# A change to a kernel

A Trainium2 kernel in Tile for eight cores. Each change is traced through the code before it is run; then its result is given, and at the end why.

## The inputs

From the reference program:

~~~python
D_MODEL = 1024
BATCH = 1
SEQ = 512
DEPTH = 1
GRID_W = 64
CTX_LEN = 256
CONV_DIM = D_MODEL
CONV_WIDTH = 31
MLSTM_HEADS = 4
MLSTM_DIM = 2 * D_MODEL
MLSTM_HEAD_DIM = MLSTM_DIM // MLSTM_HEADS
QK_CONV_WIDTH = 5
CHUNK = 128
D_FF = 4 * D_MODEL
N_MOD = 6
EPS = 1e-6
M_INIT = -1e30
IN_SIZES = (CONV_DIM, CONV_DIM, MLSTM_DIM, MLSTM_DIM, MLSTM_DIM, MLSTM_DIM, 4 * MLSTM_HEADS, D_MODEL, D_MODEL)
IN_DIM = sum(IN_SIZES)
IN_SPLITS = tuple(sum(IN_SIZES[:i + 1]) for i in range(len(IN_SIZES) - 1))
kernel_name = 'hybrid_conformer_mlstm_prefix_dit'
_first_inputs = setup_float32
_narrow_inputs = setup_float32
~~~

The reference program's inputs, by name, type and shape, before any split over the cores:

~~~text
x: bfloat16 [1, 512, 1024]
c: bfloat16 [1, 1024]
ctx: bfloat16 [1, 256, 1024]
c_ctx: bfloat16 [1024]
w_mod: bfloat16 [1, 1024, 6144]
b_mod: bfloat16 [1, 6144]
norm1_g: bfloat16 [1, 1024]
w_in: bfloat16 [1, 1024, 12304]
mlstm_gate_b: bfloat16 [1, 16]
qk_conv_w: bfloat16 [1, 5, 4096]
conv_dw_w: bfloat16 [1, 31, 1024]
conv_ln_g: bfloat16 [1, 1024]
conv_ln_b: bfloat16 [1, 1024]
w_conv_out: bfloat16 [1, 1024, 1024]
mlstm_norm_g: bfloat16 [1, 2048]
w_mlstm_out: bfloat16 [1, 2048, 1024]
w_out: bfloat16 [1, 1024, 1024]
norm2_g: bfloat16 [1, 1024]
w_ff1: bfloat16 [1, 1024, 4096]
w_ff2: bfloat16 [1, 4096, 1024]
final_g: bfloat16 [1024]
~~~

## The kernel

This version passes the check below.

~~~python
import concourse.bass as bass
from concourse import mybir
from concourse.libnrt import TRN2_NUM_CORES_PER_NODE as NODE
from concourse.libnrt import PhysicalAddress, get_dma_mask_from_physical, logical_to_physical_core_id
from concourse.replica_groups import get_hbm_peer
BF = mybir.dt.bfloat16
I32 = mybir.dt.int32
POOL = mybir.EngineType.Pool
F32 = mybir.dt.float32
ALU = mybir.AluOpType
ACTF = mybir.ActivationFunctionType
G8 = [list(range(8))]
NEG = -1.0e30
EPS = 1e-6
def input_shard_spec():
    return {
        "w_ff1": (None, None, ("core_a", "core_b", "hbm")),
        "w_ff2": (None, ("core_a", "core_b", "hbm"), None),
    }
def kernel(tc, ins, outs):
    nc = tc.nc
    pid = nc.partition_id()
    hd = pid // 2
    jh = pid % 2
    w_in = ins["w_in"][0, :, :]
    V, S, P = nc.vector, nc.scalar, nc.tensor
    def kview(ap):
        return ap.rearrange("(k p) n -> p k n", p=128)
    sb = tc.tile_pool(name="sb", bufs=1)
    psp = tc.tile_pool(name="ps", bufs=8, space=bass.MemoryType.PSUM)
    with sb as sb, psp as psp, tc.manual_schedule(engines={mybir.EngineType.PE, mybir.EngineType.DVE, mybir.EngineType.Activation, mybir.EngineType.SP, POOL}):
        uid = [0]
        def T(shape, dt=BF, name=None, tag=None):
            uid[0] += 1
            return sb.tile(shape, dt, name=f"{name or 't'}_{uid[0]}", tag=tag or name)
        def PS(shape, dt=F32):
            uid[0] += 1
            return psp.tile(shape, dt, name=f"ps_{uid[0]}", tag="ps")
        dma = nc.sync.dma_start
        def after(ins, on):
            tc.add_manual_dep(ins.ins, on.ins.name, mybir.DependencyInfo(mybir.DependencyClass.Sync, mybir.DependencyReason.DATA), reason="load behind exchange")
        def rsqrt_steps(dst, src, scale, shape, nm):
            v = T(shape, F32, nm + "_v")
            y = T(shape, F32, nm + "_y")
            a = T(shape, F32, nm + "_a")
            V.tensor_scalar(v[:], src, scale, EPS, ALU.mult, ALU.add)
            yield
            vi, yi = v[:].bitcast(I32), y[:].bitcast(I32)
            V.tensor_scalar(yi, vi, -0.5, float(0x5F3759DF), ALU.mult, ALU.add)
            for it in range(2):
                yield
                V.scalar_tensor_tensor(a[:], y[:], -0.5, y[:], ALU.mult, ALU.mult)
                yield
                V.tensor_tensor(a[:], a[:], v[:], ALU.mult)
                yield
                V.scalar_tensor_tensor(dst if it == 1 else y[:], a[:], 1.5, y[:], ALU.add, ALU.mult)
        def rsqrt(dst, src, scale):
            S.activation(dst, src, ACTF.Sqrt, scale=scale, bias=epst[0:dst.shape[0]])
            V.reciprocal(dst, dst)
        def table(func):
            S.activation(warm[:], warm[:], func)
        adma = nc.scalar.dma_start
        rowsA = T([16, 128], BF, "rowsA")
        rowsN = T([16, 128], BF, "rowsN")
        dma(out=rowsA[0:8, :], in_=ins["c"][0, :].rearrange("(k p) -> k p", p=128))
        adma(out=rowsA[8:16, :], in_=ins["c_ctx"][:].rearrange("(k p) -> k p", p=128))
        adma(out=rowsN[0:8, :], in_=ins["norm1_g"][0, :].rearrange("(k p) -> k p", p=128))
        xall = T([128, 6, 1024], BF, "xall")
        xv = ins["x"][0, :, :].rearrange("(i p) n -> p i n", p=128)
        dma(out=xall[:, 2:4, :], in_=xv[:, 0:2, :])
        wm1 = T([128, 8, 256], BF, "wm1")
        dma(out=wm1[:], in_=kview(ins["w_mod"][0, :, bass.ds(pid * 256, 256)]))
        dma(out=rowsN[8:10, :], in_=ins["b_mod"][0, bass.ds(pid * 256, 256)].rearrange("(k p) -> k p", p=128))
        dma(out=xall[:, 4, :], in_=xv[:, 2, :])
        dma(out=xall[:, 5, :], in_=xv[:, 3, :])
        own = pid * 256
        peer = hd * 512 + (1 - jh) * 256
        wk = T([128, 8, 256], BF, "wk")
        wkv = kview(w_in[:, bass.ds(own + 4096, 256)])
        dma(out=wk[:, 0:4, :], in_=wkv[:, 0:4, :])
        ones_bf = T([128, 128], BF, "ones_bf")
        nc.gpsimd.memset(ones_bf[:], 1.0)
        idb = T([128, 128], BF, "idb")
        nc.gpsimd.affine_select(idb[:], ones_bf[:], [[-1, 128]], ALU.is_equal, 0.0, base=0, channel_multiplier=1)
        warm = T([128, 1], F32, "warm")
        V.memset(warm[:], 0.0)
        epst = T([128, 1], F32, "epst")
        V.memset(epst[:], EPS)
        S.activation(warm[:], warm[:], ACTF.Exp)
        rowsB = T([128, 128], BF, "rowsB")
        nc.gpsimd.memset(rowsB[:], 0.0)
        idf = T([128, 128], F32, "idf")
        jf = T([128, 128], F32, "jf")
        onesf = T([128, 128], F32, "onesf")
        triU = T([128, 128], F32, "triU")
        triL = T([128, 128], F32, "triL")
        V.memset(onesf[:], 1.0)
        nc.gpsimd.affine_select(idf[:], onesf[:], [[-1, 128]], ALU.is_equal, 0.0, base=0, channel_multiplier=1)
        LAT = 258
        hT = T([128, 8, 772], BF, "hT")
        V.memset(hT[:, :, 256:258], 0.0)
        V.memset(hT[:, :, 770:772], 0.0)
        kpre = T([128, 2, 774], BF, "kpre")
        V.memset(kpre[:], 0.0)
        zerosf = T([128, 896], BF, "zerosf", tag="D")
        V.memset(zerosf[:], 80.0)
        pwu = PS([128, 512])
        def spin(ps, n):
            for _ in range(n):
                P.matmul(ps, ones_bf[:], kpre[:, 0, 0:512], start=True, stop=True, skip_group_check=True)
        spin(pwu[:], 2)
        pA = PS([128, 16], BF)
        P.transpose(pA[:], rowsA[:], idb[0:16, 0:16])
        spin(pwu[:], 9)
        vc = T([128, 16], F32, "vc")
        V.tensor_copy(vc[:], pA[:])
        ct = T([128, 16], F32, "ct")
        S.activation(ct[:], vc[:], ACTF.Exp, scale=-1.0)
        table(ACTF.Sqrt)
        V.tensor_scalar(ct[:], ct[:], 1.0e30, 1.0, ALU.min, ALU.add)
        V.reciprocal(ct[:], ct[:])
        csil = T([128, 8, 2], BF, "csil")
        V.tensor_tensor(csil[:], ct[:].rearrange("p (v k) -> p k v", v=2), vc[:].rearrange("p (v k) -> p k v", v=2), ALU.mult)
        pA2 = PS([128, 10], BF)
        P.transpose(pA2[:], rowsN[0:10, :], idb[0:10, 0:10])
        pm1 = PS([128, 2, 2])
        for i in range(2):
            for k in range(8):
                P.matmul(pm1[:, i, :], wm1[:, k, i * 128:(i + 1) * 128], csil[:, k, :], start=(k == 0), stop=(k == 7))
        ss = T([128, 6], F32, "ss")
        rr = T([128, 6], F32, "rr")
        dgx = T([128, 6, 128], BF, "dgx")
        def square(i, on_dve):
            junk = T([128, 1024], BF, f"junk{i}", tag=("nM", "mb")[int(on_dve)])
            if on_dve:
                V.scalar_tensor_tensor(junk[:], xall[:, i, :], 1.0, xall[:, i, :], ALU.mult, ALU.mult, accum_out=ss[:, i:i + 1])
            else:
                S.activation(junk[:], xall[:, i, :], ACTF.Square, accum_out=ss[:, i:i + 1])
        def diag(b, n):
            rsqrt(rr[:, b:b + n], ss[:, b:b + n], 1.0 / 1024)
            for i in range(b, b + n):
                V.tensor_scalar(dgx[:, i, :], idb[:], rr[:, i:i + 1], None, ALU.mult)
        square(2, False)
        square(3, True)
        diag(2, 2)
        vA = T([128, 10], F32, "vA")
        V.tensor_copy(vA[:], pA2[:])
        m1s = T([128, 2, 2], F32, "m1s")
        V.tensor_tensor(m1s[:], pm1[:], vA[:, 8:10].unsqueeze(2).to_broadcast([128, 2, 2]), ALU.add)
        m1r = T([128, 8, 4], F32, "m1r")
        with tc.collective(replica_groups=G8, shared_outs=[m1r[:]], sems=1) as cc:
            (rs,) = cc.sems
            cc.remote_dma_broadcast_einops(m1r[:], m1s[:].rearrange("p a b -> p (a b)"), remote_sem=rs, repeat="R p f -> S p R f")
            cc.wait_inc(rs, 16, acquire=[m1r[:]])
        mod1 = cc.last_trigger
        after(dma(out=wk[:, 4:8, :], in_=wkv[:, 4:8, :]), mod1)
        after(dma(out=xall[:, 0:2, :], in_=ins["ctx"][0, :, :].rearrange("(i p) n -> p i n", p=128)), mod1)
        wv = T([128, 8, 256], BF, "wv")
        after(dma(out=wv[:], in_=kview(w_in[:, bass.ds(own + 6144, 256)])), mod1)
        wg16 = T([128, 8, 16], BF, "wg16")
        dma(out=wg16[:], in_=kview(w_in[:, 10240:10256]))
        gb16 = T([128, 16], BF, "gb16")
        dma(out=gb16[:], in_=ins["mlstm_gate_b"][0:1, :].to_broadcast([128, 16]))
        rowsQ = T([15, 256], BF, "rowsQ")
        for r0, c0 in ((0, own + 2048), (5, own), (10, peer)):
            dma(out=rowsQ[r0:r0 + 5, :], in_=ins["qk_conv_w"][0, :, bass.ds(c0, 256)])
        wq = T([128, 8, 512], BF, "wq")
        after(dma(out=wq[:, :, 0:256], in_=kview(w_in[:, bass.ds(own + 2048, 256)])), mod1)
        after(dma(out=wq[:, :, 256:512], in_=kview(w_in[:, bass.ds(peer + 2048, 256)])), mod1)
        wm2 = T([128, 8, 512], BF, "wm2")
        after(dma(out=wm2[:], in_=kview(ins["w_mod"][0, :, bass.ds(2048 + pid * 512, 512)])), mod1)
        dma(out=rowsB[0:31, :], in_=ins["conv_dw_w"][0, :, bass.ds(pid * 128, 128)])
        for r0, nm in ((64, "norm2_g"), (72, "conv_ln_g"), (80, "conv_ln_b")):
            dma(out=rowsB[r0:r0 + 8, :], in_=ins[nm][0, :].rearrange("(k p) -> k p", p=128))
        dma(out=rowsB[88:96, :], in_=ins["final_g"][:].rearrange("(k p) -> k p", p=128))
        dma(out=rowsB[96:98, :], in_=ins["mlstm_norm_g"][0, bass.ds(own, 256)].rearrange("(k p) -> k p", p=128))
        dma(out=rowsB[98:100, :], in_=ins["mlstm_norm_g"][0, bass.ds(peer, 256)].rearrange("(k p) -> k p", p=128))
        dma(out=rowsB[100:104, :], in_=ins["b_mod"][0, bass.ds(2048 + pid * 512, 512)].rearrange("(k p) -> k p", p=128))
        w01 = T([128, 8, 256], BF, "w01")
        w7 = T([128, 8, 128], BF, "w7")
        w8 = T([128, 8, 128], BF, "w8")
        wo = T([128, 8, 512], BF, "wo")
        for a, c0 in ((0, 1024), (128, 0)):
            after(dma(out=w01[:, :, a:a + 128], in_=kview(w_in[:, bass.ds(c0 + pid * 128, 128)])), mod1)
        late = []
        late.append(dma(out=wo[:, :, 0:256], in_=kview(w_in[:, bass.ds(own + 8192, 256)])))
        late.append(dma(out=wo[:, :, 256:512], in_=kview(w_in[:, bass.ds(peer + 8192, 256)])))
        for w_, c0 in ((w7, 10256), (w8, 11280)):
            late.append(dma(out=w_[:], in_=kview(w_in[:, bass.ds(c0 + pid * 128, 128)])))
        xo = T([64, 1024], BF, "xo")
        for j in range(2):
            late.append(dma(out=xo[j * 32:(j + 1) * 32, :], in_=ins["x"][0, bass.ds(pid * 32 + j * 256, 32), :]))
        for d_ in late:
            after(d_, mod1)
        nc.gpsimd.affine_select(triU[:], onesf[:], [[1, 128]], ALU.is_ge, 0.0, base=0, channel_multiplier=-1)
        nc.gpsimd.affine_select(triL[:], onesf[:], [[-1, 128]], ALU.is_ge, 0.0, base=0, channel_multiplier=1)
        nc.gpsimd.affine_select(jf[:], onesf[:], [[1, 128]], ALU.is_equal, 0.0, base=-127, channel_multiplier=1)
        perm1 = T([128, 16, 8], BF, "perm1")
        nc.gpsimd.tensor_copy(perm1[:], idb[:].rearrange("p (r n) -> p n r", n=16))
        perm2 = T([128, 8, 16], BF, "perm2")
        nc.gpsimd.tensor_copy(perm2[:], idb[:].rearrange("p (n r) -> p r n", r=8))
        idm2 = T([128, 64], BF, "idm2")
        nc.gpsimd.tensor_tensor(idm2[:], idb[:, 0:64], idb[:, 64:128], ALU.add)
        idm = T([128, 32], BF, "idm")
        nc.gpsimd.tensor_tensor(idm[:], idm2[:, 0:32], idm2[:, 32:64], ALU.add)
        tapid = T([31, 48], BF, "tapid")
        nc.gpsimd.affine_select(tapid[:], ones_bf[0:31, 0:48], [[-1, 48]], ALU.is_equal, 0.0, base=4, channel_multiplier=1)
        mA = m1r[:].rearrange("p r (i v) -> p (r i) v", v=2)
        gsc = T([128, 8, 2], F32, "gsc")
        shf = T([128, 8, 2], F32, "shf")
        def modulate(dst, src, k, v, on_dve):
            if on_dve:
                V.tensor_scalar(dst, src, gsc[:, k, v:v + 1], shf[:, k, v:v + 1], ALU.mult, ALU.add)
            else:
                S.activation(dst, src, ACTF.Identity, bias=shf[:, k, v:v + 1], scale=gsc[:, k, v:v + 1])
        square(4, False)
        s5 = T([128, 2], F32, "s5")
        j5 = T([128, 2, 512], BF, "j5", tag="mb")
        V.scalar_tensor_tensor(j5[:, 0, :], xall[:, 5, 0:512], 1.0, xall[:, 5, 0:512], ALU.mult, ALU.mult, accum_out=s5[:, 0:1])
        S.activation(j5[:, 1, :], xall[:, 5, 512:1024], ACTF.Square, accum_out=s5[:, 1:2])
        V.tensor_tensor(ss[:, 5:6], s5[:, 0:1], s5[:, 1:2], ALU.add)
        diag(4, 2)
        V.scalar_tensor_tensor(gsc[:], mA[:, 8:16, :], 1.0, vA[:, 0:8].unsqueeze(2).to_broadcast([128, 8, 2]), ALU.add, ALU.mult)
        V.tensor_copy(shf[:], mA[:, 0:8, :])
        pts = [PS([128, 512]) for _ in range(8)]
        for b in range(2):
            for k in range(8):
                for q in (2 * b, 2 * b + 1):
                    P.matmul(pts[k][:, q * 128:(q + 1) * 128], xall[:, 2 + q, k * 128:(k + 1) * 128], dgx[:, 2 + q, :], start=True, stop=True, skip_group_check=True)
        for k in range(8):
            modulate(hT[:, k, LAT:LAT + 512], pts[k][:], k, 0, k % 2 == 0)
        def ctx_part():
            for kk in range(4):
                pt = PS([128, 2, 256])
                for k in (2 * kk, 2 * kk + 1):
                    for q in range(2):
                        P.matmul(pt[:, k % 2, q * 128:(q + 1) * 128], xall[:, q, k * 128:(k + 1) * 128], dgx[:, q, :], start=True, stop=True, skip_group_check=True)
                for k in (2 * kk, 2 * kk + 1):
                    modulate(hT[:, k, 0:256], pt[:, k % 2, :], k, 1, k % 2 == 1)
        def scol(st):
            return st * 128 if st < 2 else LAT + (st - 2) * 128
        def proj(ps, w, c0, rhs_of):
            for k in range(8):
                P.matmul(ps, w[:, k, c0:c0 + 128], rhs_of(k), start=(k == 0), stop=(k == 7))
        lat = lambda k: hT[:, k, LAT:LAT + 512]
        gt = {}
        def gates():
            gps = PS([128, 6, 16])
            for st in range(6):
                for k in range(8):
                    P.matmul(gps[:, st, :], hT[:, k, scol(st):scol(st) + 128], wg16[:, k, :], start=(k == 0), stop=(k == 7))
            gall = T([128, 6, 16], F32, "gall")
            V.tensor_tensor(gall[:], gps[:], gb16[:].unsqueeze(1).to_broadcast([128, 6, 16]), ALU.add)
            g4 = T([128, 4, 6], F32, "g4")
            V.tensor_copy(g4[:].rearrange("p g s -> p s g").unsqueeze(3), gall[:].rearrange("p s (g h) -> p s g h", h=4)[:, :, :, bass.ds(hd, 1)])
            gi = T([128, 2, 2, 6], F32, "gi")
            V.tensor_copy(gi[:, :, 0, :], g4[:, 0:2, :])
            V.tensor_copy(gi[:, :, 1, 0:2], g4[:, 2:4, 1::-1])
            V.tensor_copy(gi[:, :, 1, 2:6], g4[:, 2:4, 5:1:-1])
            icol, fcol = gi[:, 0, :, :], gi[:, 1, :, :]
            fab = T([128, 2, 6], F32, "fab")
            S.activation(fab[:], fcol, ACTF.Abs)
            S.activation(fab[:], fab[:], ACTF.Exp, scale=-1.0)
            S.activation(fab[:], fab[:], ACTF.Ln, bias=1.0)
            yield
            lf = T([128, 2, 6], F32, "lf")
            V.scalar_tensor_tensor(lf[:], fcol, 0.0, fab[:], ALU.min, ALU.subtract)
            ex = T([128, 2, 6], F32, "ex")
            V.memset(ex[:, :, 0:1], 0.0)
            for d in range(2):
                V.tensor_tensor_scan(ex[:, d, 1:6], onesf[:, 0:5], lf[:, d, 0:5], 0.0, ALU.mult, ALU.add)
            yield
            Fps = PS([128, 2, 6])
            P.matmul(Fps[:].rearrange("p d n -> p (d n)"), onesf[:], ex[:].rearrange("p d n -> p (d n)"), start=True, stop=False, skip_group_check=True)
            for d in range(2):
                P.matmul(Fps[:, d, :], (triU, triL)[d][:], lf[:, d, :], start=False, stop=True, skip_group_check=True)
            AF = T([128, 2, 44], F32, "AF")
            V.memset(AF[:], 0.0)
            for d in range(2):
                V.tensor_tensor(AF[:, d, 6 * d:6 * d + 6], icol[:, d, :], Fps[:, d, :], ALU.subtract)
                V.tensor_copy(AF[:, d, 32 + 6 * d:38 + 6 * d], Fps[:, d, :])
            yield
            r12 = T([12, 2, 128], F32, "r12")
            pr = PS([44, 128])
            P.matmul(pr[:], AF[:, 0, :], idf[:], start=True, stop=False)
            P.matmul(pr[:], AF[:, 1, :], jf[:], start=False, stop=True)
            for kd in range(2):
                V.tensor_copy(r12[:, kd, :], pr[32 * kd:32 * kd + 12, :])
            sc12 = T([12, 128], F32, "sc12")
            V.tensor_tensor_scan(sc12[:], r12[:, 0, :], r12[:, 0, :], NEG, ALU.max, ALU.max)
            yield
            ptm = PS([1, 12])
            P.matmul(ptm[:], sc12[:, 127:128], idf[0:12, 0:12], start=True, stop=True)
            crf = T([1, 12], F32, "crf")
            negr = T([1, 5], F32, "negr")
            V.memset(negr[:], NEG)
            V.memset(crf[:], NEG)
            for d in range(2):
                V.tensor_tensor_scan(crf[:, 6 * d + 1:6 * d + 6], ptm[:, 6 * d:6 * d + 5], negr[:], NEG, ALU.max, ALU.max)
            yield
            pcr = PS([12, 1])
            P.matmul(pcr[:], crf[:], onesf[0:1, 0:1], start=True, stop=True)
            crc = T([12, 1], F32, "crc")
            V.tensor_copy(crc[:], pcr[:])
            Mr = T([12, 128], BF, "Mr")
            V.tensor_scalar(Mr[:], sc12[:], crc[:], -1.0, ALU.max, ALU.mult)
            m12 = T([12, 2, 128], F32, "m12")
            V.tensor_tensor(m12[:, 0, :], r12[:, 1, :], Mr[:], ALU.subtract)
            V.tensor_copy(m12[:, 1, :], m12[:, 0, ::-1])
            sel = T([12, 4, 128], BF, "sel")
            selc = T([12, 4], F32, "selc")
            for i in range(2):
                V.tensor_copy(selc[:, i:i + 1], idf[0:12, bass.ds(jh * 2 + (2 + i), 1)])
                V.tensor_copy(selc[:, 2 + i:3 + i], idf[0:12, bass.ds((11 - i) - jh * 2, 1)])
            V.tensor_copy(sel[:], selc[:].unsqueeze(2).to_broadcast([12, 4, 128]))
            yield
            nM = T([128, 2, 256], F32, "nM")
            pb = PS([128, 4, 128])
            for q in range(4):
                P.matmul(pb[:, q, :], sel[:, q, :], Mr[:], start=True, stop=True)
            V.tensor_copy(nM[:, 0, :], pb[:, 0:2, :].rearrange("p a b -> p (a b)"))
            for i in range(2):
                V.tensor_copy(nM[:, 1, i * 128:(i + 1) * 128], pb[:, 2 + i, ::-1])
            pmc = PS([128, 4])
            for d in range(2):
                P.matmul(pmc[:, 2 * d:2 * d + 2], m12[:, d, :], selc[:, 2 * d:2 * d + 2], start=True, stop=True)
            emr = T([128, 4], F32, "emr")
            S.activation(emr[:], pmc[:], ACTF.Exp, scale=-1.0)
            gt["emr"] = emr
            gt["W"] = []
            for d in range(2):
                yield
                D = T([128, 6, 256], F32, f"D{d}", tag=("D", "wm2")[d])
                W = T([128, 6, 256], BF, f"W{d}")
                for st in range(6):
                    pos = st if d == 0 else (1, 0, 5, 4, 3, 2)[st]
                    a_ = AF[:, d, 6 * d + pos:6 * d + pos + 1]
                    if st < 2:
                        V.tensor_scalar(D[:, st, :], nM[:, d, :], a_, None, ALU.add)
                    else:
                        cap = capF if d == 0 else capB
                        V.scalar_tensor_tensor(D[:, st, :], nM[:, d, :], a_,
                                               cap[:, bass.ds(jh * 256 + (384 - 128 * (st - 2)), 256)], ALU.add, ALU.min)
                yield
                S.activation(W[:], D[:], ACTF.Exp)
                gt["W"].append(W)
            yield
        gg = gates()
        step = lambda: next(gg, None)
        kTo = T([128, 2, 768], BF, "kTo")
        kTp = T([128, 2, 768], BF, "kTp")
        vto = T([128, 6, 256], BF, "vto")
        vtp = T([128, 6, 256], BF, "vtp")
        def conv_silu(dst, n, wbase, src_of):
            pp = PS([128, 512])
            for m in range(5):
                P.matmul(pp[:, 0:n], dgqk[:, wbase[0], wbase[1] + m, :], src_of(m - 2), start=(m == 0), stop=(m == 4))
            th = T([128, 512], BF, "th", tag=f"th{uid[0] % 3}")
            S.activation(th[:, 0:n], pp[:, 0:n], ACTF.Tanh, scale=0.5)
            return V.scalar_tensor_tensor(dst, th[:, 0:n], 1.0, pp[:, 0:n], ALU.add, ALU.mult)
        def vproj(st):
            pv = PS([128, 256])
            for k in range(8):
                P.matmul(pv[:], hT[:, k, scol(st):scol(st) + 128], wv[:, k, :], start=(k == 0), stop=(k == 7))
            if st % 2:
                V.tensor_copy(vto[:, st, :], pv[:])
            else:
                S.copy(vto[:, st, :], pv[:])
        pls = [PS([128, 512]) for _ in range(2)]
        for k in range(8):
            for c in range(2):
                P.matmul(pls[c][:], wk[:, k, c * 128:(c + 1) * 128], lat(k), start=(k == 0), stop=(k == 7))
        square(0, False)
        square(1, True)
        diag(0, 2)
        S.copy(kpre[:, 0, 260:772], pls[0][:])
        V.tensor_copy(kpre[:, 1, 260:772], pls[1][:])
        pQ = PS([128, 2, 16], BF)
        for c in range(2):
            P.transpose(pQ[:, c, 0:15], rowsQ[:, c * 128:(c + 1) * 128], idb[0:15, 0:15])
        vQ = T([128, 2, 15], BF, "vQ")
        V.tensor_copy(vQ[:], pQ[:, :, 0:15])
        dgqk = T([128, 2, 16, 128], BF, "dgqk")
        for a, b in ((0, 5), (5, 15)):
            for c in range(2):
                nc.gpsimd.tensor_tensor(dgqk[:, c, a:b, :], idb[:].unsqueeze(1).to_broadcast([128, b - a, 128]),
                                        vQ[:, c, a:b].unsqueeze(2).to_broadcast([128, b - a, 128]), ALU.mult)
        vproj(2)
        ctx_part()
        for st in (3, 4, 5):
            vproj(st)
        step()
        hq = T([128, 8, 260], BF, "hq")
        V.tensor_copy(hq[:], hT[:, :, bass.ds(jh * 256 + (LAT - 2), 260)])
        px = PS([128, 2, 256])
        for c in range(2):
            proj(px[:, c, :], wk, c * 128, lambda k: hT[:, k, 0:256])
        V.tensor_copy(kpre[:, :, 2:258], px[:])
        pB = PS([128, 128], BF)
        P.transpose(pB[:], rowsB[:], idb[:])
        vB = T([128, 128], F32, "vB")
        V.tensor_copy(vB[:], pB[:])
        pR = PS([128, 4, 36])
        for sx in range(4):
            for g in range(4):
                P.matmul(pR[32 * sx:32 * sx + 32, g, :], rowsB[0:31, 32 * g:32 * g + 32], tapid[:, sx:sx + 36], start=True, stop=True, skip_group_check=True)
        tapw = T([128, 4, 36], BF, "tapw")
        V.tensor_scalar(tapw[:], pR[:], 0.5, None, ALU.mult)
        g2c, lng, lnb, fgc = vB[:, 64:72], vB[:, 72:80], vB[:, 80:88], vB[:, 88:96]
        mng = T([128, 4], F32, "mng")
        V.tensor_scalar(mng[:], vB[:, 96:100], 0.5, None, ALU.mult)
        capF = T([128, 896], BF, "capF")
        capB = T([128, 896], BF, "capB")
        nc.gpsimd.affine_select(capF[:], zerosf[:], [[1, 896]], ALU.is_ge, NEG, base=-384, channel_multiplier=-1)
        nc.gpsimd.affine_select(capB[:], zerosf[:], [[-1, 896]], ALU.is_ge, NEG, base=384, channel_multiplier=1)
        up = T([128, 4, 192], BF, "up", tag="dgx")
        nc.gpsimd.memset(up[:], 0.0)
        vproj(0)
        step()
        vproj(1)
        def k_conv(c, mid=None):
            conv_silu(kTo[:, c, 256:768], 512, (c, 0), lambda dl: kpre[:, c, 260 + dl:772 + dl])
            if mid:
                mid()
            conv_silu(kTo[:, c, 0:256], 256, (c, 0), lambda dl: kpre[:, c, 2 + dl:258 + dl])
        step()
        k_conv(0)
        step()
        pm2 = PS([128, 4])
        for i in range(4):
            for k in range(8):
                P.matmul(pm2[:, i:i + 1], wm2[:, k, i * 128:(i + 1) * 128], csil[:, k, 0:1], start=(k == 0), stop=(k == 7))
        m2s = T([128, 4], F32, "m2s")
        V.tensor_tensor(m2s[:], pm2[:], vB[:, 100:104], ALU.add)
        k_conv(1)
        step()
        m2r = T([128, 8, 4], F32, "m2r")
        vtf, ktf = vtp[:].rearrange("p a b -> p (a b)"), kTp[:].rearrange("p a b -> p (a b)")
        with tc.collective(replica_groups=G8, shared_outs=[vtf, ktf, m2r[:]], sems=3) as cc:
            cc.remote_dma_broadcast_einops(m2r[:], m2s[:], remote_sem=cc.sems[2], repeat="R p f -> S p R f")
            for i, (d_, s_) in enumerate(((vtf, vto), (ktf, kTo))):
                for arm in tc.SwitchCoreId([POOL], n=NODE):
                    pr_ = get_hbm_peer(arm.pa)
                    cc.remote_dma(d_, s_[:].rearrange("p a b -> p (a b)"), remote_sem=cc.sems[i],
                                  pid=pr_.peer_pid, routing_id=pr_.peer_routing_id, dma_engine_mask=pr_.peer_dma_mask)
            cc.wait_inc(cc.sems[2], 16, acquire=[m2r[:]])
            cc.wait_inc(cc.sems[0], 16, acquire=[vtf])
            cc.wait_inc(cc.sems[1], 16, acquire=[ktf])
        wd = T([128, 144, 32], BF, "wd")
        nc.gpsimd.tensor_tensor(wd[:], idm[:].unsqueeze(1).to_broadcast([128, 144, 32]),
                                tapw[:].rearrange("p g q -> p (g q)").unsqueeze(2).to_broadcast([128, 144, 32]), ALU.mult)
        wouts = [T([128, 4, 1024], BF, f"wout{i}", tag=("xall", "wq")[i]) for i in range(2)]
        dma(out=wouts[0][:], in_=kview(ins["w_out"][0, 0:512, :]))
        wf1 = T([128, 8, 512], BF, "wf1", tag="wm2")
        wf2 = T([128, 4, 1024], BF, "wf2", tag="dgqk")
        qpre = T([128, 4, 260], BF, "qpre")
        qT = T([128, 4, 256], BF, "qT")
        for c in range(4):
            pq = PS([128, 260])
            proj(pq[:], wq, c * 128, lambda k: hq[:, k, :])
            S.copy(qpre[:, c, :], pq[:])
            if c == 0:
                step()
        step()
        step()
        for c in range(4):
            conv_silu(qT[:, c, :], 256, (c % 2, 5 + 5 * (c // 2)), lambda dl: qpre[:, c, 2 + dl:258 + dl])
        dma(out=wouts[1][:], in_=kview(ins["w_out"][0, 512:1024, :]))
        mB = m2r[:].rearrange("p r f -> p (r f)")
        gcol = T([128, 16], BF, "gcol")
        V.tensor_scalar(gcol[:, 0:8], mB[:, 0:8], 0.5, None, ALU.mult)
        V.tensor_copy(gcol[:, 8:16], mB[:, 24:32])
        sh2 = T([128, 8], BF, "sh2")
        V.tensor_copy(sh2[:], mB[:, 8:16])
        G2 = T([128, 8], F32, "G2")
        V.scalar_tensor_tensor(G2[:], mB[:, 16:24], 1.0, g2c, ALU.add, ALU.mult)
        def bc8(ap):
            return ap.unsqueeze(2).to_broadcast([128, 8, 64])
        def bt(ap):
            return ap.unsqueeze(1).to_broadcast([128, 8, 64])
        def colsum(src):
            ps = PS([128, 64])
            for k in range(8):
                P.matmul(ps[:], ones_bf[:], src(k), start=(k == 0), stop=(k == 7))
            return ps
        t1 = T([128, 4, 128], BF, "t1")
        uT = T([128, 4, 128], BF, "uT", tag="u")
        def uproj(h):
            pu = PS([128, 2, 256])
            for q in range(2):
                a = LAT + 2 * h + q
                for k in range(8):
                    P.matmul(pu[:, q, :], hT[:, k, a:a + 509:4], w01[:, k, :], start=(k == 0), stop=(k == 7))
            return pu
        def ugate(h, pu):
            S.activation(t1[:, 2 * h:2 * h + 2, :], pu[:, :, 0:128], ACTF.Tanh, scale=0.5)
            V.scalar_tensor_tensor(uT[:, 2 * h:2 * h + 2, :], t1[:, 2 * h:2 * h + 2, :], 1.0, pu[:, :, 128:256], ALU.add, ALU.mult)
        pu0 = uproj(0)
        pg_ = PS([16, 128], BF)
        P.transpose(pg_[:], gcol[:], idb[:])
        grow = T([16, 128], BF, "grow")
        V.tensor_copy(grow[:], pg_[:])
        gdr = nc.dram_tensor("gate_rows", [16, 128], BF)
        gwr = dma(out=gdr[:, :], in_=grow[:])
        wmo = T([128, 4, 1024], BF, "wmo")
        for i, r0 in enumerate((own, peer)):
            dma(out=wmo[:, 2 * i:2 * i + 2, :], in_=kview(ins["w_mlstm_out"][0, bass.ds(r0, 256), :]))
        row1 = T([128, 1024], BF, "row1", tag="qpre")
        row2 = T([128, 1024], BF, "row2", tag="kpre")
        for i, r_ in enumerate((row1, row2)):
            after(dma(out=r_[:], in_=gdr[8 * i:8 * i + 8, :].rearrange("k p -> (k p)").unsqueeze(0).to_broadcast([128, 1024])), gwr)
        wco = T([128, 8, 1024], BF, "wco")
        dma(out=wco[:], in_=kview(ins["w_conv_out"][0, :, :]))
        step()
        step()
        ugate(0, pu0)
        sc = T([128, 6, 256], BF, "sc", tag="D")
        for st in range(6):
            pS = PS([128, 256])
            for c in range(4):
                kk = (kTo if c < 2 else kTp)[:, c % 2, st * 128:(st + 1) * 128]
                P.matmul(pS[:], kk, qT[:, c, :], start=(c == 0), stop=(c == 3))
            S.activation(sc[:, st, :], pS[:], ACTF.Copy, scale=0.25 * 512 ** -0.5)
            if st == 1:
                step()
        GW, emr = gt["W"], gt["emr"]
        for d in range(2):
            for st in (0, 2, 4):
                V.tensor_tensor(GW[d][:, st:st + 2, :], sc[:, st:st + 2, :], GW[d][:, st:st + 2, :], ALU.mult)
        ugate(1, uproj(1))
        o1 = T([128, 4, 256], BF, "o1")
        def oproj(c):
            po = PS([128, 256])
            proj(po[:], wo, c * 128, lambda k: hq[:, k, 2:258])
            S.activation(o1[:, c, :], po[:], ACTF.Tanh, scale=0.5)
        def oscale(c):
            V.tensor_scalar(o1[:, c, :], o1[:, c, :], 1.0, mng[:, c:c + 1], ALU.add, ALU.mult)
        oproj(0)
        pden = PS([128, 4])
        for j in range(4):
            for st in range(6):
                P.matmul(pden[:, j:j + 1], GW[j // 2][:, st, (j % 2) * 128:(j % 2 + 1) * 128], ones_bf[:, 0:1], start=(st == 0), stop=(st == 5))
        pup = PS([128, 4, 128])
        for sx in range(4):
            for g in range(4):
                P.matmul(pup[32 * sx:32 * sx + 32, g, :], uT[:, sx, 32 * g:32 * g + 32], perm1[:].rearrange("p n r -> p (n r)"), start=True, stop=True, skip_group_check=True)
        S.copy(up[:, 0:2, 32:160], pup[:, 0:2, :])
        dn = T([128, 4], F32, "dn")
        V.tensor_copy(dn[:], pden[:])
        V.scalar_tensor_tensor(dn[:], dn[:], -1.0, dn[:], ALU.mult, ALU.max)
        V.tensor_tensor(dn[:], dn[:], emr[:], ALU.max)
        V.reciprocal(dn[:], dn[:])
        dgr = T([128, 4, 128], BF, "dgr")
        for j in range(4):
            V.tensor_scalar(dgr[:, j, :], idb[:], dn[:, j:j + 1], None, ALU.mult)
        V.tensor_copy(up[:, 2:4, 32:160], pup[:, 2:4, :])
        pxo = PS([128, 8, 64], BF)
        for k in range(8):
            P.transpose(pxo[:, k, :], xo[:, k * 128:(k + 1) * 128], idb[0:64, 0:64])
        def fold_wout(lo, hi, eng=None):
            for i in range(lo, hi):
                w_ = wouts[i // 4][:, i % 4, :]
                (eng or V).tensor_tensor(w_, w_, row1[:], ALU.mult)
        fold_wout(0, 1, nc.gpsimd)
        pcT = PS([128, 4, 4, 32])
        def phase_conv(g):
            for dl in range(-4, 5):
                P.matmul(pcT[:, g, :, :], up[:, g, 32 + 8 * dl:160 + 8 * dl], wd[:, 36 * g + 4 * dl + 16:36 * g + 4 * dl + 20, :], start=(dl == -4), stop=(dl == 4), skip_group_check=True)
        phase_conv(0)
        phase_conv(1)
        prd = PS([128, 512])
        P.matmul(prd[:], ones_bf[:], dgr[:].rearrange("p a b -> p (a b)"), start=True, stop=True)
        rd = T([128, 2, 256], BF, "rd")
        S.copy(rd[:, 0, :], prd[:, 0:256])
        V.tensor_copy(rd[:, 1, :], prd[:, 256:512])
        xoT = T([128, 8, 64], F32, "xoT")
        S.copy(xoT[:], pxo[:])
        phase_conv(2)
        phase_conv(3)
        coT = T([128, 4, 4, 32], BF, "coT", tag="u")
        S.copy(coT[:].rearrange("p t g c -> p g t c"), pcT[:])
        Pm = GW[0]
        for g in range(3):
            sl = slice(2 * g, 2 * g + 2)
            for d in range(2):
                V.tensor_tensor(GW[d][:, sl, :], GW[d][:, sl, :], rd[:, d, :].unsqueeze(1).to_broadcast([128, 2, 256]), ALU.mult)
            V.tensor_tensor(Pm[:, sl, :], GW[0][:, sl, :], GW[1][:, sl, :], ALU.add)
        fold_wout(4, 5)
        oproj(1)
        pc = PS([128, 8, 16, 4])
        for t_ in range(4):
            P.matmul(pc[:, :, :, 3 - t_], coT[:, t_, :, :].rearrange("p g c -> p (g c)"), perm2[:], start=True, stop=True, skip_group_check=True)
        ea_s = T([128, 8, 2, 32], BF, "ea_s")
        eb_s = [T([128, 8, 2, 32], BF, f"eb_s{i}") for i in range(2)]
        def halves(ps):
            for j in range(2):
                yield j, ps[:, j * 256:(j + 1) * 256].rearrange("p (s t) -> p s t", s=8)
        for j, src in halves(pc[:].rearrange("p r n t -> p (r n t)")):
            S.copy(ea_s[:, :, j, :], src)
        oproj(2)
        oproj(3)
        ea = T([128, 8, 64], BF, "ea")
        eb = [T([128, 8, 64], BF, f"eb{i}") for i in range(2)]
        e6r = T([128, 2, 8, 256], BF, "e6r", tag="hT")
        e3r = [T([128, 8, 128], BF, f"e3r{g}", tag=("wk", "wd")[g]) for g in range(2)]
        sq = T([128, 4, 256], BF, "sq")
        hm = T([128, 4, 256], BF, "hm")
        with tc.collective(replica_groups=G8, shared_outs=[r[:] for r in [ea] + eb + e3r], sems=5) as cc:
            cc.remote_dma_broadcast_einops(ea[:], ea_s[:].rearrange("p s j t -> p s (j t)"), remote_sem=cc.sems[0], rearrange="R p S f -> S p R f")
            cc.wait_inc(cc.sems[0], 16, acquire=[ea[:]])
            after(dma(out=wf1[:], in_=kview(ins["w_ff1"][0, :, :])), cc.last_trigger)
            after(dma(out=wf2[:], in_=kview(ins["w_ff2"][0, :, :])), cc.last_trigger)
            fold_wout(1, 4, nc.gpsimd)
            phs = [PS([128, 256]) for _ in range(4)]
            def hcore(e):
                vv = vto if e < 2 else vtp
                for st in range(6):
                    P.matmul(phs[e][:], vv[:, st, (e % 2) * 128:(e % 2 + 1) * 128], Pm[:, st, :], start=(st == 0), stop=(st == 5))
            def hmul(e):
                oscale(e)
                V.tensor_tensor(hm[:, e, :], o1[:, e, :], phs[e][:], ALU.mult)
            def hsq(e):
                S.activation(sq[:, e, :], phs[e][:], ACTF.Square)
            hcore(0)
            pmu = colsum(lambda k: ea[:, k, :])
            hcore(1)
            hcore(2)
            hsq(0)
            mu = T([128, 64], F32, "mu")
            V.tensor_scalar(mu[:], pmu[:], 1.0 / 1024, None, ALU.mult)
            xc = T([128, 8, 64], F32, "xc")
            V.tensor_tensor(xc[:], ea[:], bt(mu[:]), ALU.subtract)
            hmul(0)
            hmul(1)
            xsq = T([128, 8, 64], BF, "rms_sq")
            S.activation(xsq[:], xc[:], ACTF.Square)
            for e in (1, 2):
                hsq(e)
            hcore(3)
            pvr = colsum(lambda k: xsq[:, k, :])
            hsq(3)
            pss = PS([128, 2])
            def eproj(n, w, mid=None):
                pp = PS([128, 512])
                for k in range(8):
                    P.matmul(pp[:], w[:, k, :], lat(k), start=(k == 0), stop=(k == 7))
                    if k == 1 and mid:
                        mid()
                for j, src in halves(pp[:]):
                    S.activation(eb_s[n][:, :, j, :], src, ACTF.Tanh, scale=0.5)
            def head_sums():
                for j in range(2):
                    for e in range(4):
                        P.matmul(pss[:, j:j + 1], sq[:, e, j * 128:(j + 1) * 128], ones_bf[:, 0:1], start=(e == 0), stop=(e == 3))
            rln = T([128, 64], F32, "rln")
            g2 = rsqrt_steps(rln[:], pvr[:], 1.0 / 1024, [128, 64], "rs")
            next(g2)
            next(g2)
            eproj(0, w7, head_sums)
            rhc = T([128, 2], F32, "rhc")
            g1 = rsqrt_steps(rhc[:], pss[:], 1.0 / 512, [128, 2], "rhs")
            hmul(2)
            for i in range(9):
                next(g2, None)
                next(g1, None)
                if i == 3:
                    hmul(3)
            for _ in g1:
                pass
            zc = T([128, 8, 64], BF, "zc")
            tcv = T([128, 8, 64], BF, "tcv")
            ycin = T([128, 8, 64], BF, "ycin")
            nc.gpsimd.tensor_tensor(xc[:], xc[:], bt(rln[:]), ALU.mult)
            cc.remote_dma_broadcast_einops(eb[0][:], eb_s[0][:].rearrange("p s j t -> p s (j t)"), remote_sem=cc.sems[1], rearrange="R p S f -> S p R f")
            nc.gpsimd.tensor_tensor(xc[:], xc[:], bc8(lng), ALU.mult)
            dgh = T([128, 2, 128], BF, "dgh")
            for j in range(2):
                V.tensor_scalar(dgh[:, j, :], idb[:], rhc[:, j:j + 1], None, ALU.mult)
            fold_wout(5, 7)
            V.tensor_tensor(zc[:], xc[:], bc8(lnb), ALU.add)
            eproj(1, w8)
            cc.remote_dma_broadcast_einops(eb[1][:], eb_s[1][:].rearrange("p s j t -> p s (j t)"), remote_sem=cc.sems[2], rearrange="R p S f -> S p R f")
            prh = PS([128, 256])
            P.matmul(prh[:], ones_bf[:], dgh[:].rearrange("p a b -> p (a b)"), start=True, stop=True)
            rh = T([128, 256], BF, "rh")
            S.copy(rh[:], prh[:])
            S.activation(tcv[:], zc[:], ACTF.Tanh, scale=0.5)
            table(ACTF.Sqrt)
            cc.wait_inc(cc.sems[1], 16, acquire=[eb[0][:]])
            cc.wait_inc(cc.sems[2], 16, acquire=[eb[1][:]])
            fold_wout(7, 8)
            t7 = T([128, 8, 64], BF, "t7", tag="th2")
            V.tensor_scalar(t7[:], eb[0][:], 0.5, 0.5, ALU.mult, ALU.add)
            V.scalar_tensor_tensor(ycin[:], tcv[:], 1.0, zc[:], ALU.add, ALU.mult)
            e3s = T([128, 2, 8, 4, 32], BF, "e3s", tag="w01")
            for o in range(8):
                pm_ = PS([128, 256])
                for e in range(4):
                    P.matmul(pm_[:], wmo[:, e, o * 128:(o + 1) * 128], hm[:, e, :], start=(e == 0), stop=(e == 3))
                V.tensor_tensor(e3s[:, o // 4, :, o % 4, :], pm_[:].rearrange("p (s t) -> p s t", s=8), rh[:].rearrange("p (s t) -> p s t", s=8), ALU.mult)
            for g in range(2):
                cc.remote_dma_broadcast_einops(e3r[g][:], e3s[:, g, :, :, :].rearrange("p s o t -> p s (o t)"), remote_sem=cc.sems[3 + g], rearrange="R p S f -> S p R f")
            for g in range(2):
                cc.wait_inc(cc.sems[3 + g], 16, acquire=[e3r[g][:]])
        t8 = T([128, 8, 64], BF, "t8", tag="t1")
        yA = T([128, 8, 64], BF, "yA", tag="nM")
        for a in (0, 4):
            pyc = PS([128, 4, 64])
            for o in range(a, a + 4):
                for k in range(8):
                    P.matmul(pyc[:, o - a, :], wco[:, k, o * 128:(o + 1) * 128], ycin[:, k, :], start=(k == 0), stop=(k == 7))
            V.tensor_tensor(yA[:, a:a + 4, :], t7[:, a:a + 4, :], pyc[:], ALU.mult)
        V.tensor_scalar(t8[:], eb[1][:], 1.0, None, ALU.add)
        pys = [PS([128, 2, 64]) for _ in range(4)]
        def pya(o, a):
            for k in range(a, a + 4):
                P.matmul(pys[o // 2][:, o % 2, :], wouts[k // 4][:, k % 4, o * 128:(o + 1) * 128], yA[:, k, :], start=(o % 2 == 0 and k == 0), stop=False, skip_group_check=True)
        for o in range(8):
            pya(o, 0)
        yB = T([128, 8, 64], BF, "yB")
        e3v = [e3r[g][:].rearrange("p (h j) f -> p h j f", h=4) for g in range(2)]
        th = T([128, 2, 2, 128], F32, "thead", tag="mb")
        tv = th[:].rearrange("p a j f -> p a (j f)")
        pym = PS([128, 2, 4, 32])
        for h in range(4):
            P.matmul(pym[:].rearrange("p j o t -> p j (o t)"), idb[:], e3v[1][:, h, :, :], start=(h == 0), stop=(h == 3))
        V.tensor_tensor(th[:], e3v[0][:, 0:2], e3v[0][:, 2:4], ALU.add)
        V.tensor_tensor(tv[:, 0], tv[:, 0], tv[:, 1], ALU.add)
        def gate_y(g, src):
            V.tensor_tensor(yB[:, 4 * g:4 * g + 4, :].rearrange("p o (j t) -> p j o t", j=2), src,
                            t8[:, 4 * g:4 * g + 4, :].rearrange("p o (j t) -> p j o t", j=2), ALU.mult)
        gate_y(0, th[:, 0].rearrange("p j (o t) -> p j o t", o=4))
        gate_y(1, pym[:])
        for o in range(8):
            pya(o, 4)
        x1 = T([128, 8, 64], F32, "x1t")
        s2 = T([128, 8, 64], BF, "rms_sq")
        h2s = [T([128, 2, 64], BF, f"h2s{g}") for g in range(4)]
        h2r = [T([128, 8, 128], BF, f"h2r{c}", tag=("kTo", "kTp", "vto", "vtp")[c]) for c in range(4)]
        r2 = T([128, 64], F32, "r2")
        r2r = T([128, 8, 64], F32, "r2r", tag="mb")
        pr2 = PS([128, 64])
        with tc.collective(replica_groups=G8, shared_outs=[r[:] for r in h2r] + [r2r[:]], sems=5) as cc:
            for g in range(4):
                gs = slice(2 * g, 2 * g + 2)
                for o in range(2 * g, 2 * g + 2):
                    for k in range(8):
                        P.matmul(pys[g][:, o % 2, :], wouts[k // 4][:, k % 4, o * 128:(o + 1) * 128], yB[:, k, :], start=False, stop=(k == 7), skip_group_check=True)
                V.tensor_tensor(x1[:, gs, :], pys[g][:], xoT[:, gs, :], ALU.add)
                S.activation(s2[:, gs, :], x1[:, gs, :], ACTF.Square)
                V.tensor_tensor(h2s[g][:], x1[:, gs, :], G2[:, gs].unsqueeze(2).to_broadcast([128, 2, 64]), ALU.mult)
                cc.remote_dma_broadcast_einops(h2r[g][:], h2s[g][:].rearrange("p k t -> p (k t)"), remote_sem=cc.sems[g], repeat="R p f -> S p R f")
            for c in range(4):
                cc.wait_inc(cc.sems[c], 16, acquire=[h2r[c][:]])
            pbi = PS([128, 4])
            fbias = T([128, 4], F32, "fbias")
            for f in range(4):
                for k in range(8):
                    P.matmul(pbi[:, f:f + 1], wf1[:, k, f * 128:(f + 1) * 128], sh2[:, k:k + 1], start=(k == 0), stop=(k == 7))
            pfs = [PS([128, 512]) for _ in range(4)]
            def ff1(k, f):
                P.matmul(pfs[f][:], wf1[:, k, f * 128:(f + 1) * 128], h2r[k // 2][:, :, (k % 2) * 64:(k % 2 + 1) * 64], start=(k == 0), stop=(k == 7))
            for f in range(4):
                ff1(0, f)
            for k in range(8):
                P.matmul(pr2[:], ones_bf[:], s2[:, k, :], start=(k == 0), stop=(k == 7))
            rsqrt(r2[:], pr2[:], 1.0 / 1024)
            cc.remote_dma_broadcast_einops(r2r[:], r2[:], remote_sem=cc.sems[4], repeat="R p f -> S p R f")
            cc.wait_inc(cc.sems[4], 16, acquire=[r2r[:]])
        V.tensor_copy(fbias[:], pbi[:])
        nc.gpsimd.memset(e6r[:], 0.0)
        for f in range(4):
            V.tensor_tensor(wf2[:, f, :], wf2[:, f, :], row2[:], ALU.mult)
        xhl = T([128, 2, 8, 64], BF, "xhl", tag="xc")
        V.tensor_copy(xhl[:, 0, :, :], x1[:])
        V.tensor_tensor(xhl[:, 1, :, :], x1[:], xhl[:, 0, :, :], ALU.subtract)
        fa = T([128, 4, 512], BF, "fa", tag="wv")
        for k, f in [(k, f) for k in range(1, 5) for f in range(4)] + [(k, f) for f in range(4) for k in range(5, 8)]:
            ff1(k, f)
        zn = T([128, 4, 512], F32, "zn", tag="xall")
        def fsq(f):
            rl = T([128, 512], BF, f"rl{f}", tag=("t1", "u", "th0", "th1")[f])
            S.activation(rl[:], zn[:, f, :], ACTF.Relu, bias=fbias[:, f:f + 1])
            V.tensor_tensor(fa[:, f, :], rl[:], rl[:], ALU.mult)
        for f in range(4):
            V.tensor_tensor(zn[:, f, :], pfs[f][:], r2r[:].rearrange("p r t -> p (r t)"), ALU.mult)
            if f:
                fsq(f - 1)
        fsq(3)
        fav = fa[:].rearrange("p f (r c t) -> p f c r t", c=4, t=16)
        e5s = T([128, 4, 2, 8, 4, 16], BF, "e5s", tag="wo")
        e5r = T([128, 4, 2, 8, 64], BF, "e5r", tag="wq")
        pieces = [(c, g) for c in range(4) for g in range(2)]
        own6 = [e6r[64 * (c % 2):64 * (c % 2) + 64, c // 2] for c in range(4)]
        with tc.collective(replica_groups=G8, shared_outs=[e5r[:, c, g] for c, g in pieces] + own6, sems=12) as cc:
            pz = {}
            def part(c, per, i, f):
                if (c, i) not in pz:
                    pz[c, i] = PS([128, per, 8, 16])
                for q in range(per):
                    dt_ = per * i + q
                    P.matmul(pz[c, i][:, q, :, :], wf2[:, f, dt_ * 128:(dt_ + 1) * 128], fav[:, f, c, :, :], start=(f == 0 and q == 0), stop=(f == 3), skip_group_check=True)
            def finish(c, per, i):
                g, o0 = per * i // 4, per * i % 4
                (V.tensor_copy, S.copy)[i % 2 if per == 2 else 1 - i](e5s[:, c, g, :, o0:o0 + per, :], pz[c, i][:].rearrange("p q s t -> p s q t"))
                if o0 + per == 4:
                    cc.remote_dma_broadcast_einops(e5r[:, c, g], e5s[:, c, g].rearrange("p s q t -> p s (q t)"), remote_sem=cc.sems[2 * c + g], rearrange="R p S f -> S p R f")
            for f in range(3):
                for c in range(2):
                    for i in range(2):
                        part(c, 4, i, f)
            for c in range(2):
                for i in range(2):
                    part(c, 4, i, 3)
                    finish(c, 4, i)
            for c, per in ((2, 4), (3, 2)):
                for i in range(8 // per):
                    for f in range(4):
                        part(c, per, i, f)
                    finish(c, per, i)
            for c, g in pieces:
                cc.wait_inc(cc.sems[2 * c + g], 16, acquire=[e5r[:, c, g]])
            st = {}
            def sums(c):
                s3 = T([128, 8, 16, 4], BF, f"s3{c}", tag=("kTo", "kTp", "vto", "vtp")[c])
                oT = T([128, 2, 16, 4], BF, f"oT{c}")
                for g in range(2):
                    gs = slice(4 * g, 4 * g + 4)
                    pfo = PS([128, 4, 16])
                    for h in range(2):
                        P.matmul(pfo[:], idb[:], xhl[:, h, gs, 16 * c:16 * c + 16], start=(h == 0), stop=False, skip_group_check=True)
                    for r in range(8):
                        P.matmul(pfo[:].rearrange("p o t -> p (o t)"), idb[:], e5r[:, c, g, r, :], start=False, stop=(r == 7), skip_group_check=True)
                    S.activation(s3[:, gs], pfo[:].unsqueeze(3).to_broadcast([128, 4, 16, 4]), ACTF.Square)
                    V.tensor_tensor(oT[:, :, :, 2 * g:2 * g + 2].rearrange("p a t q -> p q a t"), pfo[:].rearrange("p (q a) t -> p q a t", q=2),
                                    fgc[:, gs].rearrange("p (q a) -> p q a", q=2).unsqueeze(3).to_broadcast([128, 2, 2, 16]), ALU.mult)
                st[c] = s3, oT
            def turn(c):
                s3, oT = st[c]
                ps3 = PS([64, 1])
                for k in range(8):
                    P.matmul(ps3[:], s3[:, k].rearrange("p t q -> p (t q)"), ones_bf[:, 0:1], start=(k == 0), stop=(k == 7))
                pot = PS([64, 2, 128], BF)
                for a in range(2):
                    P.transpose(pot[:, a, :], oT[:, a].rearrange("p t q -> p (t q)"), idb[:])
                r3 = T([64, 1], F32, f"r3{c}")
                rsqrt(r3[:], ps3[:], 1.0 / 1024)
                e6s = T([64, 256], BF, f"e6s{c}", tag=("th0", "th1", "th2", "t1")[c])
                V.tensor_scalar(e6s[:], pot[:].rearrange("p a d -> p (a d)"), r3[:], None, ALU.mult)
                st[c] = e6s
            sums(0)
            sums(1)
            for c in range(4):
                turn(c)
                if c < 2:
                    sums(c + 2)
            for arm in tc.SwitchCoreId([POOL, mybir.EngineType.SP], n=2 * NODE):
                base = arm.logical - arm.logical % 8
                phys = [logical_to_physical_core_id(base + r, arm.node_id_4) for r in range(8)]
                mask = [get_dma_mask_from_physical(p_, phys[0]) for p_ in phys]
                rank = arm.logical % 8
                pa = PhysicalAddress.from_phys(phys[0])
                for c in range(4):
                    cc.remote_dma(own6[c][:, rank, :], st[c][:], remote_sem=cc.sems[8 + c], pid=pa.pnc, routing_id=pa.rid, dma_engine_mask=mask[rank])
                if rank == 0:
                    for c in range(4):
                        cc.wait_inc(cc.sems[8 + c], sum(bin(m_).count("1") for m_ in mask), acquire=[own6[c]])
                    for c in range(4):
                        j, t0 = c // 2, 16 * (c % 2)
                        rows = outs[0][0, j * 256:(j + 1) * 256, :].rearrange("(r t) (q d) -> t q r d", t=32, q=4)[t0:t0 + 16]
                        dma(out=rows.rearrange("t q r d -> (t q) r d"), in_=own6[c])
~~~

## The check

Each version is built for the chip and then run in the instruction-level simulator with its race detector on. The run must end, and the outputs must be finite and agree with the reference within bounds. A version can fail by a data race, a semaphore race, a deadlock, NaN or inf, wrong values, a read of memory that it has not written, or a refusal by the build. The simulator fills memory that was never written with NaN and refuses most reads of bytes that still belong to an earlier tile. Tile gives a tile its slot at its first write; tiles of one tag take their slots in the order in which the code first writes them, while other ready work may be reordered; a deadlock over slots is found when the kernel is built.

## Change 1, to the kernel above

~~~diff
--- before.py
+++ after.py
@@ -380,6 +380,8 @@
             P.transpose(pQ[:, c, 0:15], rowsQ[:, c * 128:(c + 1) * 128], idb[0:15, 0:15])
         vQ = T([128, 2, 15], BF, "vQ")
         V.tensor_copy(vQ[:], pQ[:, :, 0:15])
+        vQf = T([128, 2, 5], F32, "vQf")
+        V.tensor_copy(vQf[:], pQ[:, :, 0:5])
         dgqk = T([128, 2, 16, 128], BF, "dgqk")
         for a, b in ((0, 5), (5, 15)):
             for c in range(2):
@@ -415,6 +417,11 @@
         nc.gpsimd.affine_select(capB[:], zerosf[:], [[-1, 896]], ALU.is_ge, NEG, base=384, channel_multiplier=1)
         up = T([128, 4, 192], BF, "up", tag="dgx")
         nc.gpsimd.memset(up[:], 0.0)
+        kacc = T([128, 2, 256], F32, "kacc", tag="D")
+        for c in range(2):
+            nc.gpsimd.tensor_scalar(kacc[:, c, :], kpre[:, c, 0:256], vQf[:, c, 0:1], None, ALU.mult)
+            for m in range(1, 5):
+                nc.gpsimd.scalar_tensor_tensor(kacc[:, c, :], kpre[:, c, m:m + 256], vQf[:, c, m:m + 1], kacc[:, c, :], ALU.mult, ALU.add)
         vproj(0)
         step()
         vproj(1)
@@ -422,7 +429,6 @@
             conv_silu(kTo[:, c, 256:768], 512, (c, 0), lambda dl: kpre[:, c, 260 + dl:772 + dl])
             if mid:
                 mid()
-            conv_silu(kTo[:, c, 0:256], 256, (c, 0), lambda dl: kpre[:, c, 2 + dl:258 + dl])
         step()
         k_conv(0)
         step()
@@ -433,6 +439,9 @@
         m2s = T([128, 4], F32, "m2s")
         V.tensor_tensor(m2s[:], pm2[:], vB[:, 100:104], ALU.add)
         k_conv(1)
+        kth = T([128, 2, 256], BF, "kth", tag=f"th{uid[0] % 3}")
+        S.activation(kth[:], kacc[:], ACTF.Tanh, scale=0.5)
+        V.scalar_tensor_tensor(kTo[:, :, 0:256], kth[:], 1.0, kacc[:], ALU.add, ALU.mult)
         step()
         m2r = T([128, 8, 4], F32, "m2r")
         vtf, ktf = vtp[:].rearrange("p a b -> p (a b)"), kTp[:].rearrange("p a b -> p (a b)")
@@ -644,7 +653,7 @@
                 pp = PS([128, 512])
                 for k in range(8):
                     P.matmul(pp[:], w[:, k, :], lat(k), start=(k == 0), stop=(k == 7))
-                    if k == 1 and mid:
+                    if k == 3 and mid:
                         mid()
                 for j, src in halves(pp[:]):
                     S.activation(eb_s[n][:, :, j, :], src, ACTF.Tanh, scale=0.5)
~~~

### Trace

1. The diff, hunk by hunk.
 - Hunk 1: new `vQf` [128,2,5] F32 with its own tag, copied by VectorE from `pQ[:, :, 0:5]`, a bf16 PSUM tile.
 - Hunk 2: new `kacc` [128,2,256] F32 on tag `"D"`; ten GpSimd instructions read `kpre` and `vQf`.
 - Hunk 3: `k_conv` loses the 256-column call that filled `kTo[:, c, 0:256]`; two `pp` PSUM tiles and two `th` tiles go.
 - Hunk 4: new `kth` [128,2,256] BF on a `th` tag; ScalarE Tanh, then one VectorE write of `kTo[:, :, 0:256]`.
 - Hunk 5: in `eproj`, `mid()` runs after k = 3 instead of k = 1.

2. `vQf`. Does `pQ[:, :, 0:5]` hold anything at the copy? The two transposes write `pQ[:, c, 0:15]` for c = 0, 1, and columns 0 to 4 lie inside. Both copies out of `pQ` are VectorE, so no second engine reads that bank. The narrow-write rule for PSUM concerns writes; this is a bf16 read with a 4-byte SBUF output. Rows 0 to 4 of `rowsQ` come from `(0, own + 2048)`, the own k taps, which `wbase` = (c, 0) selected from `dgqk[:, c, 0..4]`. The bf16 values widen exactly. Growth is 40 bytes before padding, so a space sum is skipped.

3. Indices of the new convolution. The removed call read `kpre[:, c, 2 + dl:258 + dl]` with dl = m − 2.
 - m = 0: old 0:256, new `kpre[:, c, 0:256]` with tap 0.
 - m = 2: old 2:258, new 2:258 with tap 2.
 - m = 4: old 4:260, new 4:260 with tap 4.
 The highest column read is 259. Columns 0, 1, 258 and 259 come from `V.memset(kpre[:], 0.0)`; 2 to 257 come from `V.tensor_copy(kpre[:, :, 2:258], px[:])`; the latent copies begin at 260. All are written above the GpSimd block, so each read has a producer and the padding is zero. Tile orders VectorE writes before GpSimd reads.

4. The accumulation. m = 0 writes `kacc[:, c, :]` as a product; m = 1 to 4 write kpre·tap + kacc in place. Output and second input are the same pattern, elementwise, so element j depends on element j only. The Trainium skill warns that consecutive Pool instructions are no barrier between Q7 cores; here each core reads only the 16 partitions it wrote, and Tile tracks the read-after-write as well. The sum is F32, so no bf16 partial sum arises.

5. Legality. Every operand of the ten instructions is in SBUF: `kpre` BF, `vQf` F32, `kacc` F32. `pQ` itself is read by VectorE, not GpSimd, so the ban on GpSimd in PSUM is respected. The pointer scalar `vQf[:, c, m:m + 1]` is [128,1] F32, and all operands start at partition 0. Is `scalar_tensor_tensor` accepted on GpSimd? The printed kernel uses that engine for `tensor_tensor`, `tensor_copy`, `memset` and `affine_select`, while every earlier `scalar_tensor_tensor` is on `V`. The Trainium skill does not say whether GpSimd takes this form; it describes general elementwise loops there. No printed line refuses it, but this stays the open point.

6. Tag `"D"`, one slot. The first writes come from `zerosf`, `kacc`, `D0`, `sc`. `zerosf` is last read by the `affine_select` calls for `capF` and `capB`, which stand just above `kacc` on the same engine, so the release does not wait on anything later. When is `D0` written? The first eight `step()` calls are: 1 after `vproj(5)`, 2 after `vproj(0)`, 3 before `k_conv(0)`, 4 after it, 5 after the new `kTo` write, 6 inside the q loop at c = 0, then 7 and 8. Call 7 ends at the yield before `D0` and call 8 writes `D0`. By then `kacc` has had its last readers, the Tanh and the VectorE product, earlier in code. `sc` follows after `D0` is read in call 9. Sizes are 1792, 2048, 6144 and 3072 bytes; the slot already holds 6144.

7. Cycles. GpSimd reaches `kacc` after the memset of `up`, whose tag `dgx` needs the `ctx_part` matmuls, all earlier. `kacc` then needs `px`, also earlier. ScalarE's `kth` waits for GpSimd, and VectorE's product waits for ScalarE. The later GpSimd work, the remote DMAs of `kTo`, waits for VectorE. Every wait points back in program order, so a cycle does not form.

8. `kth` and the `th` tags. The tag is `uid[0] % 3`, so one of three names; the tile is 2·256·2 = 1024 bytes, equal to `th`. If it falls on a tag of a `k_conv` tile, that tile's only reader is a VectorE instruction already issued, and the slot then frees. The changed `uid` values move later `th` tiles among th0 to th2; `t7`, `rl` and `e6s` are written long after those readers. A fixed tag is not assumed to hold a particular earlier tile.

9. `kTo` completeness. `k_conv(0)` and `k_conv(1)` write `kTo[:, c, 256:768]`; the new write covers 0:256 for both c. The arithmetic is (tanh(0.5·k) + 1)·k, as in `conv_silu`. It precedes `cc.remote_dma(d_, s_...)` and the `pS` matmuls, so the peer gets full rows. Removing two `pp` tiles lowers PSUM demand and takes no wait that another buffer used. `kpre`'s slot passes to `row2`, whose DMA must now also follow the GpSimd reads; Tile's release covers all accessors.

10. `mid` at k = 3. `head_sums` runs between the k = 3 and k = 4 matmuls of `pp`. `pss` is still first written after `pp`, so PSUM slot order is unchanged. Different live tiles never share a bank, so the starts of `pss` cannot clear bits of `pp`. `hsq(3)` is above `eproj`, so `sq` is ready without later work. `g1` reads `pss` below `eproj(0, ...)`, and `mid` still fires once. This closes.

11. Weighing. Indices, taps, slot order, waits and arithmetic all close. The riskiest new access is `kacc` in the slot of `zerosf` and `D0`, closed by the `capF`/`capB` calls standing above it and by `D0` coming only at the eighth `step()`. The remaining doubt is a refusal of the GpSimd `scalar_tensor_tensor`, which no printed line supports. The forecast is that the version passes.

Verdict before the run: it passes the check (chance of passing: 74 in 100).

### Result

The version was refused by the build.

~~~text
ValueError: I-555: Engine Pool is invalid for TensorScalarPtr instruction. Must be DVE. A scalar_tensor_tensor runs only on the Vector engine (DVE), and the compiler refuses the program. Use nc.vector.scalar_tensor_tensor
~~~

## Trying a fix

Steps 5 and 11 left this point open: the message refuses `scalar_tensor_tensor` on Pool, which is the m = 1 to 4 call of hunk 2, eight instructions over both c. This repair keeps the multiply and the add on GpSimd in forms that it takes. Product and sum become two `tensor_tensor` calls, the form of `dgqk`. The m = 0 `tensor_scalar` with a pointer scalar could share the named TensorScalarPtr, so it takes that form too.

~~~diff
--- before.py
+++ after.py
@@ -418,9 +418,10 @@
         up = T([128, 4, 192], BF, "up", tag="dgx")
         nc.gpsimd.memset(up[:], 0.0)
-        kacc = T([128, 2, 256], F32, "kacc", tag="D")
+        kacc = T([128, 3, 256], F32, "kacc", tag="D")
         for c in range(2):
-            nc.gpsimd.tensor_scalar(kacc[:, c, :], kpre[:, c, 0:256], vQf[:, c, 0:1], None, ALU.mult)
+            nc.gpsimd.tensor_tensor(kacc[:, c, :], kpre[:, c, 0:256], vQf[:, c, 0:1].to_broadcast([128, 256]), ALU.mult)
             for m in range(1, 5):
-                nc.gpsimd.scalar_tensor_tensor(kacc[:, c, :], kpre[:, c, m:m + 256], vQf[:, c, m:m + 1], kacc[:, c, :], ALU.mult, ALU.add)
+                nc.gpsimd.tensor_tensor(kacc[:, 2, :], kpre[:, c, m:m + 256], vQf[:, c, m:m + 1].to_broadcast([128, 256]), ALU.mult)
+                nc.gpsimd.tensor_tensor(kacc[:, c, :], kacc[:, c, :], kacc[:, 2, :], ALU.add)
         vproj(0)
         step()
@@ -441,6 +442,6 @@
         k_conv(1)
         kth = T([128, 2, 256], BF, "kth", tag=f"th{uid[0] % 3}")
-        S.activation(kth[:], kacc[:], ACTF.Tanh, scale=0.5)
-        V.scalar_tensor_tensor(kTo[:, :, 0:256], kth[:], 1.0, kacc[:], ALU.add, ALU.mult)
+        S.activation(kth[:], kacc[:, 0:2, :], ACTF.Tanh, scale=0.5)
+        V.scalar_tensor_tensor(kTo[:, :, 0:256], kth[:], 1.0, kacc[:, 0:2, :], ALU.add, ALU.mult)
         step()
         m2r = T([128, 8, 4], F32, "m2r")
~~~

No GpSimd call keeps the refused form. The products use a third row of `kacc`: 3072 bytes in a slot that already holds 6144, so the patch itself adds no space. Eighteen Pool instructions replace ten, on the same partitions, with F32 sums. New risks are the mixed bf16 and F32 inputs on GpSimd, and a space overflow from `vQf` that the refusal may have hidden. Both look small, so a pass is expected. Chance of passing: 86 in 100.

The patched version passed the check.

The run confirms that GpSimd takes these `tensor_tensor` calls with mixed bf16 and F32 inputs, and that `vQf` fits; the patched version was not run on a chip. The patch cures the fault for the check and keeps the accumulation on GpSimd. It gives up the fused step and the m = 0 `tensor_scalar`, whose replacement no run tested alone, so whether it was needed is not proven.

## Why change 1 failed

The deciding rule comes from the message: a `scalar_tensor_tensor` runs only on the Vector engine. Shapes, dtypes, slots and order play no part in it. Before the change every `scalar_tensor_tensor` of the kernel stood on `V`, which is what protected it.

On a chip. The build refuses this version, so no program exists and nothing reaches a chip.

The trace in hindsight. Step 5 met the exact place, asked "Is `scalar_tensor_tensor` accepted on GpSimd?" and noted that "every earlier `scalar_tensor_tensor` is on `V`". Step 11 then took "no printed line supports" a refusal as a reason to forecast a pass, although the absence of a printed refusal is no support for the form. The Trainium skill's page on the Vector engine names `scalar_tensor_tensor` among the instructions that error NCC_IBIR297 concerns, but that error compares the start partitions of SBUF inputs and is no rule about the engine. Step 5 also passed over the new `nc.gpsimd.tensor_scalar`, a form that the printed kernel uses on `V` only; the patched version avoids it, so its fate on GpSimd stays open. The finding about slot `"D"` in step 6 holds and serves the patched version too, whose larger `kacc` still fits there, but it did not decide the refusal.

To carry over. When a change puts an instruction form on GpSimd that the kernel used only on VectorE, check that engine's support for that form by name; by the message, `scalar_tensor_tensor` is Vector only, while a `tensor_tensor` product and sum built on GpSimd.
